# SBUF placement of the pre-norm gain tile and the split first-up weight block, and the order of the three split-precision matmuls in the feed-forward block products

A Trainium2 kernel in raw Bass, reviewed for correctness before it was run.

## The reference

~~~python
import jax, jax.numpy as jnp
from jax import lax
import numpy as np
D_MODEL = 1024
BATCH = 1
SEQ = 512
DEPTH = 1
CHUNK = 64
Q_BLOCK = 128
SB_HEADS = 8
SB_HEAD_DIM = 64
SB_WIDTH = SB_HEADS * SB_HEAD_DIM
RET_HEADS = 4
RET_KEY_DIM = 128
RET_VALUE_DIM = 128
RET_QK_WIDTH = RET_HEADS * RET_KEY_DIM
RET_V_WIDTH = RET_HEADS * RET_VALUE_DIM
D_FF = 4 * D_MODEL
RMS_EPS = 1e-6
GN_EPS = 1e-5
ROPE_BASE = 10000.0
SPLIT_SIZES = (SB_WIDTH, SB_WIDTH, SB_WIDTH,
               RET_QK_WIDTH, RET_QK_WIDTH, RET_V_WIDTH, RET_V_WIDTH,
               D_MODEL, D_MODEL)
SPLIT_POINTS = tuple(int(p) for p in np.cumsum(SPLIT_SIZES)[:-1])
W_IN_COLS = int(sum(SPLIT_SIZES))
kernel_name = "sandwich_macaron_stickbreak_retention_hybrid"
def rms_norm(x, g):
    xf = x.astype(jnp.float32)
    y = xf * lax.rsqrt(jnp.mean(xf * xf, axis=-1, keepdims=True) + RMS_EPS)
    return (y * g.astype(jnp.float32)).astype(x.dtype)
def swiglu(h, w_gate, w_up, w_down):
    return (jax.nn.silu(h @ w_gate) * (h @ w_up)) @ w_down
def rotary(x, pos):
    half = x.shape[-1] // 2
    inv_freq = ROPE_BASE ** (-jnp.arange(half, dtype=jnp.float32) / half)
    ang = pos[:, None] * inv_freq[None, :]
    cos = jnp.cos(ang)[None, :, None, :]
    sin = jnp.sin(ang)[None, :, None, :]
    x1, x2 = x[..., :half], x[..., half:]
    return jnp.concatenate([x1 * cos - x2 * sin, x1 * sin + x2 * cos], axis=-1)
def stick_breaking_attention(q, k, v):
    seq = q.shape[1]
    scale = q.shape[-1] ** -0.5
    outs = []
    for i in range(seq // Q_BLOCK):
        start, end = i * Q_BLOCK, (i + 1) * Q_BLOCK
        qb = q[:, start:end]
        kb = k[:, :end]
        vb = v[:, :end]
        z = jnp.einsum('bqhd,bkhd->bhqk', qb, kb) * scale
        t_pos = start + jnp.arange(Q_BLOCK)
        s_pos = jnp.arange(end)
        causal = s_pos[None, :] < t_pos[:, None]
        log_keep = jnp.where(causal, jax.nn.log_sigmoid(-z), 0.0)
        suffix = lax.cumsum(log_keep, axis=3, reverse=True)
        between = jnp.concatenate(
            [suffix[..., 1:], jnp.zeros_like(suffix[..., :1])], axis=-1)
        w = jnp.where(causal, jnp.exp(jax.nn.log_sigmoid(z) + between), 0.0)
        outs.append(jnp.einsum('bhqk,bkhd->bqhd', w, vb))
    return jnp.concatenate(outs, axis=1)
def retention_chunkwise(q, k, v, log_gamma):
    b, seq, h, dk = q.shape
    dv = v.shape[-1]
    n = seq // CHUNK
    qc = q.reshape(b, n, CHUNK, h, dk)
    kc = k.reshape(b, n, CHUNK, h, dk)
    vc = v.reshape(b, n, CHUNK, h, dv)
    idx = jnp.arange(CHUNK, dtype=jnp.float32)
    diff = idx[:, None] - idx[None, :]
    inner_decay = jnp.where(diff[None] >= 0,
                            jnp.exp(jnp.maximum(diff, 0.0)[None] * log_gamma[:, None, None]),
                            0.0)
    scores = jnp.einsum('bnchd,bnmhd->bnhcm', qc, kc) * inner_decay
    inner = jnp.einsum('bnhcm,bnmhe->bnche', scores, vc)
    k_decay = jnp.exp((CHUNK - 1 - idx)[:, None] * log_gamma[None, :])
    chunk_kv = jnp.einsum('bnmhd,bnmhe->nbhde', kc * k_decay[None, None, :, :, None], vc)
    chunk_decay = jnp.exp(CHUNK * log_gamma)[None, :, None, None]
    def step(state, kv):
        return chunk_decay * state + kv, state
    _, prev_states = lax.scan(step, jnp.zeros((b, h, dk, dv), jnp.float32), chunk_kv)
    q_decay = jnp.exp((idx + 1.0)[:, None] * log_gamma[None, :])
    cross = jnp.einsum('bnchd,nbhde->bnche', qc * q_decay[None, None, :, :, None], prev_states)
    return (inner + cross).reshape(b, seq, h, dv)
def head_group_norm(o):
    mu = jnp.mean(o, axis=-1, keepdims=True)
    var = jnp.mean(jnp.square(o - mu), axis=-1, keepdims=True)
    return (o - mu) * lax.rsqrt(var + GN_EPS)
def setup_inputs(seed: int = 0) -> dict:
    key = jax.random.key(seed)
    ks = jax.random.split(key, 20)
    def dense(k, fan_in, fan_out):
        return jax.random.normal(k, (DEPTH, fan_in, fan_out), jnp.float32) * fan_in ** -0.5
    def gain(k):
        return 1.0 + 0.02 * jax.random.normal(k, (DEPTH, D_MODEL), jnp.float32)
    return {
        "x": jax.random.normal(ks[0], (BATCH, SEQ, D_MODEL), jnp.float32),
        "g_ffn1_pre": gain(ks[1]),
        "g_ffn1_post": gain(ks[2]),
        "w_ffn1_gate": dense(ks[3], D_MODEL, D_FF),
        "w_ffn1_up": dense(ks[4], D_MODEL, D_FF),
        "w_ffn1_down": dense(ks[5], D_FF, D_MODEL),
        "g_mix_pre": gain(ks[6]),
        "w_in": dense(ks[7], D_MODEL, W_IN_COLS),
        "w_proj_sb": dense(ks[8], SB_WIDTH, D_MODEL),
        "w_proj_ret": dense(ks[9], RET_V_WIDTH, D_MODEL),
        "w_out": dense(ks[10], D_MODEL, D_MODEL),
        "g_mix_post": gain(ks[11]),
        "g_ffn2_pre": gain(ks[12]),
        "g_ffn2_post": gain(ks[13]),
        "w_ffn2_gate": dense(ks[14], D_MODEL, D_FF),
        "w_ffn2_up": dense(ks[15], D_MODEL, D_FF),
        "w_ffn2_down": dense(ks[16], D_FF, D_MODEL),
    }
def reference(x, g_ffn1_pre, g_ffn1_post, w_ffn1_gate, w_ffn1_up, w_ffn1_down,
              g_mix_pre, w_in, w_proj_sb, w_proj_ret, w_out, g_mix_post,
              g_ffn2_pre, g_ffn2_post, w_ffn2_gate, w_ffn2_up, w_ffn2_down):
    b, seq, _ = x.shape
    f32 = jnp.float32
    pos = jnp.arange(seq, dtype=f32)
    log_gamma = jnp.log(1.0 - 2.0 ** (-5.0 - jnp.arange(RET_HEADS, dtype=f32)))
    for l in range(DEPTH):
        h = rms_norm(x, g_ffn1_pre[l])
        x = x + 0.5 * rms_norm(swiglu(h, w_ffn1_gate[l], w_ffn1_up[l], w_ffn1_down[l]),
                               g_ffn1_post[l])
        h = rms_norm(x, g_mix_pre[l])
        proj = h @ w_in[l]
        (q_sb, k_sb, v_sb, q_r, k_r, v_r, g_r,
         gate_sb, gate_ret) = jnp.split(proj, SPLIT_POINTS, axis=-1)
        shp_sb = (b, seq, SB_HEADS, SB_HEAD_DIM)
        o_sb = stick_breaking_attention(q_sb.reshape(shp_sb).astype(f32),
                                        k_sb.reshape(shp_sb).astype(f32),
                                        v_sb.reshape(shp_sb).astype(f32))
        o_sb = o_sb.reshape(b, seq, SB_WIDTH).astype(x.dtype)
        shp_qk = (b, seq, RET_HEADS, RET_KEY_DIM)
        qr = rotary(q_r.reshape(shp_qk).astype(f32), pos)
        kr = rotary(k_r.reshape(shp_qk).astype(f32), pos) * RET_KEY_DIM ** -0.5
        vr = v_r.reshape(b, seq, RET_HEADS, RET_VALUE_DIM).astype(f32)
        o_r = head_group_norm(retention_chunkwise(qr, kr, vr, log_gamma))
        o_r = (o_r.reshape(b, seq, RET_V_WIDTH) * jax.nn.silu(g_r.astype(f32))).astype(x.dtype)
        merged = (jax.nn.sigmoid(gate_sb) * (o_sb @ w_proj_sb[l])
                  + jax.nn.sigmoid(gate_ret) * (o_r @ w_proj_ret[l]))
        x = x + rms_norm(merged @ w_out[l], g_mix_post[l])
        h = rms_norm(x, g_ffn2_pre[l])
        x = x + 0.5 * rms_norm(swiglu(h, w_ffn2_gate[l], w_ffn2_up[l], w_ffn2_down[l]),
                               g_ffn2_post[l])
    return x
_drawn_inputs = setup_inputs
def setup_inputs(seed=0):
    import zlib
    import numpy as np
    out = dict(_drawn_inputs(seed))
    spreads = {}
    factors = {'g_ffn1_pre': 2.904,
     'g_ffn1_post': 4.391,
     'g_mix_post': 11.022,
     'g_ffn2_pre': 19.849,
     'g_ffn2_post': 33.831}
    for name, (base, spread) in spreads.items():
        noise = np.random.default_rng([zlib.crc32(name.encode()), seed]).standard_normal(out[name].shape)
        drawn = base * np.exp(spread * noise) if base else spread * noise
        out[name] = __import__('jax').numpy.asarray(drawn.astype(out[name].dtype))
    for name, factor in factors.items():
        out[name] = (out[name] * factor).astype(out[name].dtype)
    return out
~~~

## The kernel before

This version passed the check below.

Parts that the change does not touch are left out, as marked.

~~~python
from contextlib import ExitStack
import numpy as np
import concourse.bass as bass
from concourse import mybir
ALU = mybir.AluOpType
ACT = mybir.ActivationFunctionType
F32 = mybir.dt.float32
F32R = mybir.dt.float32r
P = 128
T = 512
D = 1024
KD = D // P
TT = T // P
FF = 4096
NF = FF // P
SBH, SBD = 8, 64
RH, RD = 4, 128
PAIRS = SBH * SBD // P
RMS_EPS, GN_EPS = 1e-6, 1e-5
ARENA = 212832
UNIT = KD * P
SLOTS = 4
AHEAD = 2
HALF = T // 2
KH = KD // 2
PRODUCTS = 7
NG = NF // 2
PE_ORDER = (1, 2, 6, 7, 5, 4, 3)
SPLIT_ORDER = (1, 2, 7, 6, 5, 4, 3)
DOWN_ORDER = (1, 7, 6, 4, 5, 2, 3)
DOWN_UNITS = 8
CHUNKS = 4
LEFT = 3
PLACE = {7: 0, 5: 1, 4: 2, 3: 3, 1: 4, 2: 5, 6: 6}
RAW11, RAW21, RAW12, RAW22 = range(4)
FIRST_SPLITS = ((RAW11, 0, UNIT), (RAW21, 0, UNIT // 2), (RAW21, UNIT // 2, UNIT // 2), (RAW12, 0, UNIT // 2),
                (RAW12, UNIT // 2, UNIT // 2), (RAW22, 0, UNIT // 2), (RAW22, UNIT // 2, UNIT // 2))
FIRST_FREE = {1: 5, 2: 5, 6: 6}
# ... lines 39 to 44 left out
U_V = U_DOWN1 + PRODUCTS * DOWN_UNITS
U_HEADS = U_V + 8
U_MERGE = U_HEADS + 5 * PAIRS
U_OUT = U_MERGE + 4 * KD
U_UP2 = U_OUT + KD
U_DOWN2 = U_UP2 + PRODUCTS * NG
U_END = U_DOWN2 + PRODUCTS * DOWN_UNITS
# ... lines 52 to 54 left out
C_QSB, C_KSB, C_VSB, C_QR, C_KR, C_VR, C_GR, C_GATE_SB, C_GATE_RET = 0, 4, 8, 12, 16, 20, 24, 28, 36
IDENT, EPS, MEAN, NEG_TRI, NEG_ONES = 0, 128, 130, 258, 386
CONST_COLS = 514
CONST_BYTES = 2080
LINE = 2048
GAP = 512
UP_OFF = 64
# ... lines 62 to 80 left out
FILLS = [("q", 0), ("k", 0)]
for _p in range(PAIRS):
    FILLS += [("qr", _p), ("kr", _p)] + ([("q", _p + 1), ("k", _p + 1)] if _p + 1 < PAIRS else []) + [("g", _p)]
FILL_COL = {"q": C_QSB, "k": C_KSB, "qr": C_QR, "kr": C_KR, "g": C_GR}
SHARE = (15, 13, 11, 9, 6)
def schedule_heads():
# ... lines 87 to 115 left out
    for n in range(len(groups)):
        dealt.append(dealt[-1] + share[n // 2 % len(share)])
    lead, last = 2 * KD + 4, per_pair * PAIRS - 6
    need = (len(FILLS) - 1) * KD
    events, at = fill[:lead], lead
    for n, group in enumerate(groups):
        events += group
        if n < last:
            upto = lead + (need - lead) * dealt[n + 1] // dealt[last]
        elif n < last + 2:
            upto = need + KD // 2 * (n + 1 - last)
        else:
            upto = need + KD + (len(fill) - need - KD) * (n - 1 - last) // (len(groups) - last - 2)
        events += fill[at:upto]
        at = upto
# ... lines 131 to 145 left out
def build(nc, x, gains, w_gate1, w_up1, w_down1, w_in, w_proj_sb, w_proj_ret, w_out,
          w_gate2, w_up2, w_down2, const, decay_t, rope_t, x_mid, out):
    with ExitStack() as ctx:
        base = -(-nc.sbuf_base // 32) * 32
        ctx.enter_context(nc.sbuf_tensor("arena", [P, ARENA // 4], F32))
# ... lines 151 to 155 left out
                top[0] += size
            assert off + size <= ARENA, (name, off + size)
            return nc.alloc_sbuf_tensor_at(name, shape, dt, offset=base + off), off + size
        small_at = ARENA - 5 * 32 - 8 * P - CONST_BYTES
        cst, e = place("cst", [P, CONST_COLS], at=small_at)
        ssq, e = place("ssq", [P, 2 * TT], at=e)
        std, e = place("std", [P, 2 * TT], at=e)
        rstd, e = place("rstd", [P, 2 * TT], at=e)
        v_sum, e = place("v_sum", [P, TT, RH], at=e)
        tri, e = place("tri", [P, 2 * P], F32R, at=e)
        x_tok, _ = place("x_tok", [P, TT, D])
        h_at = top[0]
        h_hi, _ = place("h_hi", [P, KD, T], F32R)
        h_lo, _ = place("h_lo", [P, KD, T], F32R)
        w_raw, _ = place("w_raw", [P, SLOTS, UNIT])
        w_hi, w_lo, u_hi, u_lo, w_sum = [], [], [], [], []
        raster = top[0]
        mix_at = raster + 2 * SLOTS * UNIT * 4 + GAP
        for i in range(PRODUCTS):
            at = raster + 2 * i * UNIT * 4 + (GAP if i >= SLOTS else 0)
            w_hi.append(place(f"w_hi{i}", [P, UNIT], F32R, at=at)[0])
            w_lo.append(place(f"w_lo{i}", [P, UNIT], F32R, at=at + UNIT * 4)[0])
            at = raster + 2 * i * UNIT * 4
            u_hi.append(place(f"u_hi{i}", [P, UNIT], F32R, at=at + UP_OFF)[0])
            at += UNIT * 4
            w_sum.append(place(f"w_sum{i}", [P, UNIT], at=at + UP_OFF)[0])
            u_lo.append(place(f"u_lo{i}", [P, UNIT], F32R, at=at + UP_OFF)[0])
        act_at = raster + 2 * PRODUCTS * UNIT * 4 + GAP
        act, ea = place("act", [P, 2, 2, NG, HALF], at=act_at)
        a22_hi, e = place("a22_hi", [P, KH, HALF], F32R, at=0)
        a22_lo, e = place("a22_lo", [P, KH, HALF], F32R, at=e)
        s4_hi, e = place("s4_hi", [P, KH, HALF], F32R, at=e)
        s4, _ = place("s4", [P, KH, HALF], at=e)
        s4_lo, e = place("s4_lo", [P, KH, HALF], F32R, at=e)
        assert e == h_at
        a1_hi, e = place("a1_hi", [P, KD, HALF], F32R, at=h_at)
        a1_lo, e = place("a1_lo", [P, KD, HALF], F32R, at=e)
        s1_hi, e = place("s1_hi", [P, KH, HALF], F32R, at=e)
        s1, _ = place("s1", [P, KH, HALF], at=e)
        s1_lo, e = place("s1_lo", [P, KH, HALF], F32R, at=e)
        s2_hi, e = place("s2_hi", [P, KH, HALF], F32R, at=e)
        s2, _ = place("s2", [P, KH, HALF], at=e)
        s2_lo, e = place("s2_lo", [P, KH, HALF], F32R, at=e)
        s3_hi, e = place("s3_hi", [P, KH, HALF], F32R, at=ea)
        s3, _ = place("s3", [P, KH, HALF], at=e)
        s3_lo, e = place("s3_lo", [P, KH, HALF], F32R, at=e)
        a1, e1 = place("a1", [P, KD, HALF], at=e)
        m7_c, _ = place("m7_c", [P, T], at=e)
        m1_c, e = place("m1_c", [P, T], at=e1)
        u2_c, e = place("u2_c", [P, T], at=e)
        assert e <= small_at
        d_sum, e = place("d_sum", [P, DOWN_UNITS, UNIT], at=h_at)
        d_m1_raw = [place(f"d_m1_raw{i}", [P, UNIT], at=at)[0] for i, at in
                    enumerate((ea + 3 * UNIT * 4, ea, ea + UNIT * 4, 0))]
        d_t1 = [place(f"d_t1_{q}", [P, UNIT], at=at)[0] for q, at in
                ((4, ea + 3 * UNIT * 4), (5, 2 * UNIT * 4), (6, 3 * UNIT * 4), (7, ea + 4 * UNIT * 4))]
        l_hi, l_lo, e = [], [], mix_at
        for i in range(LEFT):
            l_hi.append(place(f"l_hi{i}", [P, CHUNKS, HALF], F32R, at=e)[0])
            l_lo.append(place(f"l_lo{i}", [P, CHUNKS, HALF], F32R, at=e + UNIT * 4)[0])
            e += 2 * UNIT * 4
        assert e <= act_at
        d_m1, e = place("d_m1", [P, 2, T], at=ea)
        d_m7, e = place("d_m7", [P, 2, T], at=e)
        d_u2, e = place("d_u2", [P, 2, T], at=e)
        xn_m, e = place("xn_m", [P, 2, D], at=e)
        assert e <= small_at
        g_m, e = place("g_m", [P, 2, D], at=act_at + 2 * NG * HALF * 4)
        junk_m, e = place("junk_m", [P, D], at=e)
        quarter = NG * HALF * 4
        g_f, e = place("g_f", [P, 2, D], at=act_at + 4096)
        b22_hi, e = place("b22_hi", [P, UNIT], F32R, at=e)
        a21_hi, e = place("a21_hi", [P, KH, HALF], F32R, at=act_at + quarter + 4096)
        b22_lo, e = place("b22_lo", [P, UNIT], F32R, at=act_at + quarter + 12288)
        a21_lo, e = place("a21_lo", [P, KH, HALF], F32R, at=act_at + 2 * quarter + 4096)
        xn_f, e = place("xn_f", [P, 2, D], at=act_at + 3 * quarter + 4096)
        junk_f, e = place("junk_f", [P, D], at=e)
        assert e <= ea
        decay, e = place("decay", [P, RH, T], at=mix_at)
        rope, e = place("rope", [P, 2, T], at=e)
        region = e
        assert region % GAP == 0
        en = region + 6 * D * 4
        sp_hi, e2 = place("sp_hi", [P, 2, T], F32R, at=0)
        sp_lo, e2 = place("sp_lo", [P, 2, T], F32R, at=e2)
        gn_c, e2 = place("gn_c", [P, T], at=e2)
        cum_hi, e2 = place("cum_hi", [P, 2, 2, T - P], F32R, at=e2)
        assert e2 <= TT * D * 4
        sp, e3 = place("sp", [P, 2, T], at=region)
        wt, e3 = place("wt", [P, 4, T], at=e3)
        gn_t, e3 = place("gn_t", [P, T], at=e3)
        cum_lo, e3 = place("cum_lo", [P, 2, 2, T - P], F32R, at=e3)
        cum, e3 = place("cum", [P, 2, T - P], at=e3)
        assert e3 <= en
        v_sb, e3 = place("v_sb", [P, TT, T], at=en)
        v_r, e3 = place("v_r", [P, TT, T], at=e3)
        qk_hi, e3 = place("qk_hi", [P, 2, 2, T], F32R, at=e3)
        qk_lo, e3 = place("qk_lo", [P, 2, 2, T], F32R, at=e3)
        qk_r, e3 = place("qk_r", [P, 2, T], at=e3)
        g_r, e3 = place("g_r", [P, T], at=e3)
        proj_t, e3 = place("proj_t", [P, T], at=e3)
        oe = (small_at - 4 * PAIRS * T * 4) // GAP * GAP
        assert e3 <= oe, (e3, oe)
        o_sb_hi, e4 = place("o_sb_hi", [P, PAIRS, T], F32R, at=oe)
        o_sb_lo, e4 = place("o_sb_lo", [P, PAIRS, T], F32R, at=e4)
        o_r_hi, e4 = place("o_r_hi", [P, RH, T], F32R, at=e4)
        gn_l, _ = place("gn_l", [P, RH, T], at=e4)
        o_r_lo, e4 = place("o_r_lo", [P, RH, T], F32R, at=e4)
        sig, e6 = place("sig", [P, 4, T], at=region)
        tm, e6 = place("tm", [P, 2, 2, T], at=e6)
        assert e6 <= en
        m_hi, e5 = place("m_hi", [P, KD, T], F32R, at=en)
        m_lo, e5 = place("m_lo", [P, KD, T], F32R, at=e5)
        assert e5 <= oe, (e5, oe)
        ps = ctx.enter_context(nc.psum_tensor("ps", [P, 8, T], F32))
        def sem(name):
            return ctx.enter_context(nc.semaphore(name))
        raw_full = [sem(f"raw_full{i}") for i in range(SLOTS)]
        w_hi_done, w_lo_done, unit_done = sem("w_hi_done"), sem("w_lo_done"), sem("unit_done")
        ident_in, const_in, tables_in = sem("ident_in"), sem("const_in"), sem("tables_in")
        x_in = [sem(f"x_in{t}") for t in range(TT)]
        g_in = [sem(f"g_in{i}") for i in range(6)]
        y_ready, y_squared, y_std, y_rstd, y_scaled, x_done = (
            sem("y_ready"), sem("y_squared"), sem("y_std"), sem("y_rstd"), sem("y_scaled"), sem("x_done"))
        x_squared, x_std, x_rstd, xn_done, xt_done, h_hi_done, h_lo_done = (
            sem("x_squared"), sem("x_std"), sem("x_rstd"), sem("xn_done"), sem("xt_done"), sem("h_hi_done"),
            sem("h_lo_done"))
        silu_done, a_done = sem("silu_done"), sem("a_done")
        f_sum, l_hi_done, l_lo_done = sem("f_sum"), sem("l_hi_done"), sem("l_lo_done")
        r_load = [sem(f"r_load{q}") for q in range(DOWN_UNITS)]
        r_full = [sem(f"r_full{q}") for q in range(DOWN_UNITS)]
        y_squared_first, y_first = sem("y_squared_first"), sem("y_first")
        m1_in = [sem(f"m1_in{i}") for i in range(SLOTS)]
        t1_made = sem("t1_made")
        r_neg, d_copied, d_summed, y_half, m1_added = (
            sem("r_neg"), sem("d_copied"), sem("d_summed"), sem("y_half"), sem("m1_added"))
        xn_first, xt_first, hi_first, lo_first, w_head_hi, w_head_lo = (
            sem("xn_first"), sem("xt_first"), sem("hi_first"), sem("lo_first"), sem("w_head_hi"), sem("w_head_lo"))
        a1_kept, comb_done, s_hi_done, s_lo_done = sem("a1_kept"), sem("comb_done"), sem("s_hi_done"), sem("s_lo_done")
        t_done, copied, summed = sem("t_done"), sem("copied"), sem("summed")
        x_left = [sem("x_left0"), sem("x_left1")]
        v_ready, v_copied = sem("v_ready"), sem("v_copied")
        q_hi_done, q_lo_done, rope_mul, rope_done, g_copied = (
            sem("q_hi_done"), sem("q_lo_done"), sem("rope_mul"), sem("rope_done"), sem("g_copied"))
# ... lines 300 to 330 left out
        O_SB, O_RET, FILL = 4, 5, 6
        GATE_BANK = (6, 7)
        G_PRE1, G_POST1, G_PRE_MIX, G_POST_MIX, G_PRE2, G_POST2 = range(6)
        G_TILE = (g_f[:, 0, :], g_m[:, 0, :], g_m[:, 1, :], g_f[:, 0, :], g_f[:, 1, :], g_m[:, 0, :])
        XN, JUNK = (xn_f, xn_m, xn_f), (junk_f, junk_m, junk_f)
        B_UP, B_M2, B_DOWN = (0, 1), 2, 3
        B_GATE, B_FIRST_UP = ((4, 1), (0, 1)), (2, 3)
        LAST = SLOTS
# ... lines 339 to 354 left out
        def channels_of(half):
            return slice(half * KH, (half + 1) * KH)
        def pair_cols(tile):
            return tile[:, :].rearrange("p (f t) -> p f t", f=2)
# ... lines 359 to 363 left out
        SUM_AT = (0, 2, 3, 5, 6, 7, 8, 9, 12, 13, 14, 15, 18, 19, 20, 21)
# ... lines 365 to 373 left out
        N_T = 4 * (NG - 1)
        T_ORDER = (7, 6, 4, 5)
        N_SUMS = 3 * (NG - 1)
        FIRST_AT = {RAW11: (u_hi[PLACE[1]], u_lo[PLACE[1]]), RAW21: (u_hi[PLACE[2]], u_lo[PLACE[2]]),
                    RAW12: (u_hi[PLACE[6]], u_lo[PLACE[6]]), RAW22: (b22_hi, b22_lo)}
        block = ctx.enter_context(nc.Block())
        @block.sync
        def _(sp_eng):
# ... lines 382 to 391 left out
            def ffn_loads(fi, u0, wg, wu, wd, x_src):
                ud = u0 + PRODUCTS * NG
                def block(slot, p):
                    w = wg if slot in (RAW11, RAW21) else wu
                    d0 = 0 if slot in (RAW11, RAW12) else KH
                    return w.rearrange("(k p) c -> p k c", p=P)[:, d0:d0 + KH, bass.ts(p, 2 * P)]
                def fetch(slot, src, used=None):
                    if used is not None:
# ... lines 400 to 518 left out
        def _(pe):
            def evacuated(f):
                kind, p = FILLS[f]
                if kind in ("q", "k"):
                    pe.wait_ge(q_lo_done, 2 * p + "qk".index(kind) + 1)
                elif kind in ("qr", "kr"):
                    pe.wait_ge(rope_mul, 3 * (2 * p + ("qr", "kr").index(kind)) + 3)
                else:
                    pe.wait_ge(g_copied, p + 1)
            def bank_read(i):
                tile = score_tiles[i]
                if tile[1] < 2:
                    pe.wait_ge(w_raw_done, sb_tiles.index(tile) + 1)
                else:
                    pe.wait_ge(w_ret, ret_tiles.index(tile) + 1)
            def product(bank, w_at, src_hi, src_lo, first, last, out_cols=slice(0, T)):
                (slot, col) = w_at
                wh, wl = w_hi[slot][:, col:col + P], w_lo[slot][:, col:col + P]
                pe.matmul(ps[:, bank, out_cols], wh, src_hi, start=first, stop=False)
                pe.matmul(ps[:, bank, out_cols], wh, src_lo, start=False, stop=False)
                return pe.matmul(ps[:, bank, out_cols], wl, src_hi, start=False, stop=last)
            def row_product(bank, s_hi, s_lo, slot, col, first, last):
                wh, wl = w_hi[slot][:, col:col + T], w_lo[slot][:, col:col + T]
                pe.matmul(ps[:, bank, :], s_hi, wh, start=first, stop=False)
                pe.matmul(ps[:, bank, :], s_hi, wl, start=False, stop=False)
                return pe.matmul(ps[:, bank, :], s_lo, wh, start=False, stop=last)
            def unit(u, slot, bank, hi, lo, nk=KD):
                pe.wait_ge(w_lo_done, u + 1)
                for k in range(nk):
                    last = product(bank, (slot, k * P), hi[:, k, :], lo[:, k, :], k == 0, k == nk - 1)
                last.then_inc(unit_done, 1)
            def transposed(n, t):
                pe.wait_ge(xn_done, TT * n + t + 1)
                for k in range(KD):
                    mm = pe.transpose(ps[:, tile_bank(n, t, k // KH), tok(k % KH)], XN[n][:, t % 2, k * P:(k + 1) * P],
                                      c(IDENT))
                mm.then_inc(xt_done, 1)
            def turn_identity(count):
                for _ in range(count):
                    pe.transpose(ps[:, 5, 0:P], c(IDENT), c(IDENT))
            def transposed_half(t, half):
                pe.wait_ge(xn_done if half else xn_first, t + 1)
                for k in range(KH):
                    mm = pe.transpose(ps[:, 2 * t + half, tok(k)], XN[0][:, t, (half * KH + k) * P:(half * KH + k + 1) * P],
                                      c(IDENT))
                mm.then_inc(xt_done if half else xt_first, 1)
            def first_gate_head():
                pe.wait_ge(lo_first, 2)
                wh, wl = FIRST_AT[RAW11]
                for part in range(2):
                    if part == 0:
                        pe.wait_ge(w_head_lo, 1)
                    else:
                        pe.wait_ge(w_lo_done, U_UP1 + 1)
                    for f in range(2):
                        o = ps[:, B_GATE[0][0], f * HALF:(f + 1) * HALF]
                        for k in (2 * part, 2 * part + 1):
                            cols = slice((2 * k + f) * P, (2 * k + f + 1) * P)
                            pe.matmul(o, wh[:, cols], A11[0][:, k, :], start=f == 0 and k == 0, stop=False,
                                      skip_group_check=True)
                            pe.matmul(o, wh[:, cols], A11[1][:, k, :], start=False, stop=False, skip_group_check=True)
                            mm = pe.matmul(o, wl[:, cols], A11[0][:, k, :], start=False, stop=False,
                                           skip_group_check=True)
                mm.then_inc(unit_done, 1)
            def blocks(bank, weights, hi, lo, first, last):
                for f in range(2):
                    o = ps[:, bank, f * HALF:(f + 1) * HALF]
                    for k in range(KH):
                        col = (2 * k + f) * P
                        wh, wl = weights[0][:, col:col + P], weights[1][:, col:col + P]
                        pe.matmul(o, wh, hi[:, k, :], start=first and f == 0 and k == 0, stop=False,
                                  skip_group_check=True)
                        pe.matmul(o, wh, lo[:, k, :], start=False, stop=False, skip_group_check=True)
                        mm = pe.matmul(o, wl, hi[:, k, :], start=False, stop=last and k == KH - 1,
                                       skip_group_check=True)
                return mm
            A11, A12 = (a1_hi[:, 0:KH], a1_lo[:, 0:KH]), (a1_hi[:, KH:KD], a1_lo[:, KH:KD])
            A21, A22 = (a21_hi, a21_lo), (a22_hi, a22_lo)
            def product_of(m, bank):
                stream = {1: A11, 2: A12, 3: (s4_hi, s4_lo), 4: A22, 5: (s1_hi, s1_lo), 6: (s2_hi, s2_lo),
                          7: (s3_hi, s3_lo)}[m]
                blocks(bank, (u_hi[PLACE[m]], u_lo[PLACE[m]]), *stream, m in (1, 2, 7), m in (2, 3, 4)
                       ).then_inc(unit_done, 1)
            def first_gate(fi, u0, half, d):
                if half == 0:
                    pe.wait_ge(w_lo_done, u0 + (1, 3)[d])
                    if d == 0:
                        pe.wait_ge(a1_kept, 2 * fi + 1)
                    if d == 0 or fi == 0:
                        pe.wait_ge(h_lo_done, 2 * TT * fi + 2)
                elif d == 0:
                    pe.wait_ge(h_lo_done, 2 * TT * fi + TT)
                mm = blocks(B_GATE[fi][half], FIRST_AT[(RAW11, RAW21)[d]], *((A11, A12), (A21, A22))[half][d], d == 0, d == 1)
                if half == 0 or d == 1:
                    mm.then_inc(unit_done, 1)
            def first_up(fi, u0, half, d):
                if half == 0:
                    pe.wait_ge(w_lo_done, u0 + (5, 7)[d])
                    if d == 0:
                        pe.wait_ge(a1_kept, 2 * fi + 2)
                blocks(B_FIRST_UP[half], FIRST_AT[(RAW12, RAW22)[d]], *((A11, A12), (A21, A22))[half][d], d == 0, d == 1
                       ).then_inc(unit_done, 1)
            def pair(fi, u0, p, par, second=False):
                b0, c0, n0 = fi * NF, fi * N_SUMS - 3, u0
                bank = B_UP[par]
                pe.wait_ge(w_lo_done, p * PRODUCTS + (n0 + 1))
                if second:
                    pe.wait_ge(silu_done, 2 * NG * fi + 2)
                else:
                    pe.wait_ge(a_done, p * 2 + (b0 - 2))
                product_of(1, bank)
                pe.wait_ge(w_lo_done, p * PRODUCTS + (n0 + 2))
                if second:
                    pe.wait_ge(a_done, b0 + 1)
                else:
                    pe.wait_ge(summed, p * 3 + (c0 - 2))
                product_of(2, B_M2)
                pe.wait_ge(w_lo_done, p * PRODUCTS + (n0 + 4))
                pe.wait_ge(copied, p * 3 + (c0 + 1))
                if second:
                    pe.wait_ge(s_lo_done, 4 * fi + 1)
                product_of(6, bank)
                if second:
                    pe.wait_ge(s_lo_done, 4 * fi + 2)
                    pe.wait_ge(a_done, b0 + 2)
                else:
                    pe.wait_ge(summed, p * 3 + c0)
                product_of(7, B_DOWN)
                pe.wait_ge(w_lo_done, p * PRODUCTS + (n0 + 5))
                pe.wait_ge(copied, p * 3 + (c0 + 2))
                if second:
                    pe.wait_ge(s_lo_done, 4 * fi + 3)
                product_of(5, bank)
                pe.wait_ge(w_lo_done, p * PRODUCTS + (n0 + 6))
                pe.wait_ge(copied, p * 3 + (c0 + 3))
                product_of(4, B_DOWN)
                pe.wait_ge(w_lo_done, p * PRODUCTS + (n0 + 7))
                pe.wait_ge(summed, p * 3 + (c0 + 2))
                if second:
                    pe.wait_ge(s_lo_done, 4 * fi + 4)
                product_of(3, bank)
            def up_rest(fi, u0):
                for d in range(2):
                    first_gate(fi, u0, 1, d)
# ... lines 663 to 665 left out
                with pe.Fori(1, NG // 2) as turn:
                    i = turn * 2
                    for j in range(2):
                        pair(fi, u0, i + j, j)
            def down_unit(fi, ud, u, tiles=(0, 1), last=False):
                ph, q = divmod(u, DOWN_UNITS)
                m, n = DOWN_ORDER[ph], u // 2
                wh, wl, lh, ll = w_hi[u % SLOTS], w_lo[u % SLOTS], l_hi[n % LEFT], l_lo[n % LEFT]
                first = m in (1, 7, 6) and q == 0
                for g in range(2):
                    cols = slice(g * T, (g + 1) * T)
                    for tile in tiles:
                        o, at = ps[:, down_banks(m)[tile], :], slice(tile * P, (tile + 1) * P)
                        sh, sl = lh[:, 2 * (q % 2) + g, at], ll[:, 2 * (q % 2) + g, at]
                        pe.matmul(o, sh, wh[:, cols], start=first and g == 0, stop=False, skip_group_check=True)
                        pe.matmul(o, sh, wl[:, cols], start=False, stop=False, skip_group_check=True)
                        mm = pe.matmul(o, sl, wh[:, cols], start=False, stop=last and g == 1, skip_group_check=True)
                return mm
            def down(fi, u0, between):
                ud = u0 + PRODUCTS * NG
                for n in range(PRODUCTS * CHUNKS):
# ... lines 687 to 700 left out
                    if n < PRODUCTS * CHUNKS - 1:
                        for u in (2 * n, 2 * n + 1):
                            pe.wait_ge(w_lo_done, ud + u + 1)
                            down_unit(fi, ud, u, last=m in (3, 4) and u % DOWN_UNITS == DOWN_UNITS - 1
                                      ).then_inc(unit_done, 1)
                    else:
# ... lines 707 to 736 left out
            def values_sb(t):
# ... lines 738 to 748 left out
                if t < TT - 1:
                    mm.then_inc(v_ready, 1)
            def values_r(j, tiles, last):
                u = U_V + 4 + j
                pe.wait_ge(w_lo_done, u + 1)
                for kk in range(2):
                    k = 2 * j + kk
                    for t in tiles:
                        mm = row_product(2 * t + 1, h_hi[:, k, tok(t)], h_lo[:, k, tok(t)], v_slot(4 + j), kk * T,
                                         k == 0, k == KD - 1)
                        if k == KD - 1 and t < TT - 1:
                            mm.then_inc(v_ready, 1)
                if last:
                    mm.then_inc(unit_done, 1)
            values_sb(0)
# ... lines 764 to 777 left out
            for ev in events:
# ... lines 779 to 793 left out
                elif ev[0] == "z":
                    p, hh, b = ev[1]
                    W = T - b * P
# ... lines 797 to 818 left out
                elif ev[0] == "s":
                    p, hh, b = ev[1]
                    W = T - b * P
                    zi = score_tiles.index(ev[1])
                    pe.wait_ge(sp_hi_done, ns + 1)
                    pe.matmul(ps[:, zi % 4, 0:W], tri[:, 0:P], sp_hi[:, hh, 0:W], start=False, stop=True,
                              skip_group_check=True)
                    pe.wait_ge(sp_lo_done, ns + 1)
                    mm = pe.matmul(ps[:, zi % 4, 0:W], tri[:, 0:P], sp_lo[:, hh, 0:W], start=False, stop=True,
                                   skip_group_check=True)
                    if b < TT - 1:
                        later = slice(b * P, T - P)
                        pe.wait_ge(cum_lo_done, cum_count(ns - 2))
                        pe.matmul(ps[:, zi % 4, P:W], tri[:, P:2 * P], cum_hi[:, hh, (b + 1) % 2, later],
                                  start=False, stop=True, skip_group_check=True)
                        mm = pe.matmul(ps[:, zi % 4, P:W], tri[:, P:2 * P], cum_lo[:, hh, (b + 1) % 2, later],
                                       start=False, stop=True, skip_group_check=True)
                    mm.then_inc(s_done, 1)
                    ns += 1
                elif ev[0] == "o":
                    p, hh, b = ev[1]
                    W = T - b * P
# ... lines 841 to 852 left out
                    pe.matmul(o, vv, wt[:, no % 4, 0:W], start=(b == TT - 1), stop=True,
                              skip_group_check=True).then_inc(o_done, 1)
                    no += 1
                elif ev[0] == "gate":
# ... lines 857 to 868 left out
            def merge(d, par, waits, first=0):
                for j, (hi, lo, nk) in enumerate(((h_hi, h_lo, KD), (h_hi, h_lo, KD),
                                                  (o_sb_hi, o_sb_lo, PAIRS), (o_r_hi, o_r_lo, RH))):
                    if j < first:
# ... lines 873 to 877 left out
                    if not waits and par == 0 and j == 3:
                        pe.wait_ge(or_lo_done, RH)
                    unit(d * 4 + U_MERGE + j, j, merge_bank(par, j), hi, lo, nk)
            merge(0, 0, False, first=2)
            merge(1, 1, False)
# ... lines 883 to 931 left out
        def _(act_eng):
# ... lines 933 to 1002 left out
            def comb_hi(fi, m):
                hi, whole = {6: (s2_hi, s2), 7: (s3_hi, s3), 5: (s1_hi, s1), 3: (s4_hi, s4)}[m]
                act_eng.wait_ge(comb_done, 8 * fi + {7: 5, 6: 6, 3: 7, 5: 8}[m])
                act_eng.activation(hi[:, :, :], whole[:, :, :], ACT.Copy).then_inc(s_hi_done, 1)
            def weights_hi(fi, u0, p, m):
                slot = PLACE[m]
# ... lines 1009 to 1057 left out
            def ffn(fi, u0, between):
                ud = u0 + PRODUCTS * NG
                c0 = N_SUMS * fi - 3
                def turn_of(p, par, last=False, first=False):
                    if first:
                        keep_m1(fi, u0, p, par)
# ... lines 1064 to 1071 left out
                    if first:
                        keep_m7(fi, u0, p)
                    if not last:
                        weights_hi(fi, u0, p + 1, 1)
                    if not first:
                        keep_u2(fi, u0, p, par)
                    if last:
                        chunk_hi(fi, ud, 0)
                    else:
                        weights_hi(fi, u0, p + 1, 2)
                    if not first:
                        keep_m7(fi, u0, p)
                    if last:
                        unit_hi(fi, ud, 0)
                        chunk_hi(fi, ud, 1)
# ... lines 1087 to 1229 left out
            for ev in chain_first(events):
# ... lines 1231 to 1244 left out
                elif ev[0] == "z":
                    p, hh, b = ev[1]
                    W = T - b * P
# ... lines 1248 to 1264 left out
                elif ev[0] == "split" and ev[1][1] == 0:
                    b = ev[1][2]
                    W = T - b * P
# ... lines 1268 to 1280 left out
                elif ev[0] == "s":
                    p, hh, b = ev[1]
                    W = T - b * P
# ... lines 1284 to 1361 left out
        def _(dve):
# ... lines 1363 to 1420 left out
            def stream_lo(n, t):
                dve.wait_ge(h_hi_done, TT * n + t + 1)
                if n == 1 or t < 2:
                    hi, lo = (h_hi, h_lo) if n == 1 else (a1_hi, a1_lo)
                    dve.tensor_tensor(lo[:, :, tok(t)], bank_pair(t).rearrange("p b (k c) -> p (b k) c", c=P),
                                      hi[:, :, tok(t)].bitcast(F32), ALU.subtract).then_inc(h_lo_done, 1)
                else:
                    dve.tensor_tensor(a21_lo[:, :, tok(t - 2)], block_of(n, t, 0), a21_hi[:, :, tok(t - 2)].bitcast(F32),
# ... lines 1429 to 1433 left out
            def stream_sums(n, t):
                made_before = 4 * n + 4 * (t - 2)
                dve.wait_ge(a1_kept, n + t - 1)
                dve.tensor_tensor(half(s3, t), a1[:, 0:KH, tok(t - 2)], block_of(n, t, 0), ALU.subtract).then_inc(comb_done, 1)
                dve.wait_ge(comb_done, made_before + 1)
                dve.tensor_tensor(half(s2, t), block_of(n, t, 1), half(s3, t), ALU.subtract).then_inc(comb_done, 1)
                if n:
                    dve.wait_ge(x_left[1], 32)
                dve.wait_ge(comb_done, made_before + 2)
                dve.tensor_tensor(half(s4, t), a1[:, KH:KD, tok(t - 2)], half(s2, t), ALU.subtract).then_inc(comb_done, 1)
                dve.tensor_tensor(half(s1, t), half(s2, t), a1[:, 0:KH, tok(t - 2)], ALU.add).then_inc(comb_done, 1)
            def comb_lo(fi, m):
                dve.wait_ge(s_hi_done, 4 * fi + (6, 7, 5, 3).index(m) + 1)
                hi, lo, whole = {6: (s2_hi, s2_lo, s2), 7: (s3_hi, s3_lo, s3), 5: (s1_hi, s1_lo, s1),
                                 3: (s4_hi, s4_lo, s4)}[m]
                if m in (6, 7):
                    dve.wait_ge(comb_done, 8 * fi + 8)
                dve.tensor_tensor(lo[:, :, :], whole[:, :, :], hi[:, :, :].bitcast(F32), ALU.subtract
                                  ).then_inc(s_lo_done, 1)
            def weights_lo(fi, u0, p, m):
# ... lines 1454 to 1463 left out
            def first_lo(u0, i):
                raw, c0, cols = FIRST_SPLITS[i]
                if u0 == U_UP1 and i == 0:
                    c0, cols = UNIT // 2, UNIT // 2
                hi, lo = FIRST_AT[raw]
                dve.wait_ge(w_hi_done, u0 + i + 1)
                dve.tensor_tensor(lo[:, c0:c0 + cols], w_raw[:, raw, c0:c0 + cols], hi[:, c0:c0 + cols].bitcast(F32),
                                  ALU.subtract).then_inc(w_lo_done, 1)
            def free(u0, p, m):
# ... lines 1473 to 1524 left out
            def ffn(fi, u0, between):
                ud = u0 + PRODUCTS * NG
                c0, s0 = N_SUMS * fi - 3, 2 * NG * fi
                def turn_of(p, par, last=False, first=False):
                    if not first:
                        weights_lo(fi, u0, p, 6)
# ... lines 1531 to 1538 left out
                    weights_lo(fi, u0, p, 3)
                    if not last:
                        weights_lo(fi, u0, p + 1, 1)
                        weights_lo(fi, u0, p + 1, 2)
                        if first:
                            up_second(u0, p, par, p * 3 + (c0 + 3))
                        sum_t3(fi, u0, p + 1)
                    if last:
                        chunk_lo(fi, 0)
                        unit_lo(ud, 0)
                    if not first:
                        up_second(u0, p, par, p * 3 + (c0 + 3))
                    if last:
                        unit_lo(ud, 1)
                        sum_t1_down(fi, ud, 0)
                    else:
                        sum_t2(fi, u0, p + 1)
                    gate_second(u0, p)
                    if last:
                        chunk_lo(fi, 1)
                        sum_t1_down(fi, ud, 1)
# ... lines 1560 to 1740 left out
            for ev in chain_first(events):
# ... lines 1742 to 1745 left out
                if ev[0] == "mm" and ev[2] == KD - 1:
# ... lines 1747 to 1759 left out
                    elif kind in ("qr", "kr"):
# ... lines 1761 to 1763 left out
                        wait(dve, z_ready, 12 * s)
                        lo, hi = slice(0, RD // 2), slice(RD // 2, RD)
                        dve.tensor_tensor(qk_r[:, j, :], bank, rope[:, 0, :], ALU.mult).then_inc(rope_mul, 1)
                        dve.tensor_tensor(proj_t[lo, :], ps[hi, FILL + f % 2, :], rope[hi, 1, :], ALU.mult
                                          ).then_inc(rope_mul, 1)
                        dve.tensor_tensor(proj_t[hi, :], ps[lo, FILL + f % 2, :], rope[lo, 1, :], ALU.mult
                                          ).then_inc(rope_mul, 1)
                        dve.wait_ge(rope_mul, 3 * nrope + 3)
# ... lines 1772 to 1774 left out
                elif ev[0] == "z":
                    p, hh, b = ev[1]
                    W = T - b * P
# ... lines 1778 to 1790 left out
                elif ev[0] == "split" and ev[1][1] == 0:
                    b = ev[1][2]
                    W = T - b * P
# ... lines 1794 to 1922 left out
_WEIGHTS = ("w_ffn1_gate", "w_ffn1_up", "w_ffn1_down", "w_in", "w_proj_sb", "w_proj_ret", "w_out",
            "w_ffn2_gate", "w_ffn2_up", "w_ffn2_down")
_GAINS = ("g_ffn1_pre", "g_ffn1_post", "g_mix_pre", "g_mix_post", "g_ffn2_pre", "g_ffn2_post")
def kernel(**inputs):
# ... lines 1927 to 1930 left out
    def give(name, a):
        a = np.ascontiguousarray(a)
        arrays[name] = a
        aps[name] = nc.dram_tensor(name, a.shape, F32, kind="ExternalInput").ap()
# ... lines 1935 to 1938 left out
    x_mid = nc.dram_tensor("x_mid", (T, D), F32, kind="Internal").ap()
    out = nc.dram_tensor("out", (T, D), F32, kind="ExternalOutput").ap()
# ... lines 1941 to 1945 left out
~~~

## The change

The change moves the hi and lo halves of the fourth first-pair weight block (`b22_hi`, `b22_lo`) so that they sit at the same address phase as the other block operands, `UP_OFF` past a raster multiple. The gain tile `g_f` moves down by `GAP` so that the block still fits inside its quarter of `act`. In `blocks`, the low weight part now multiplies first, and the high part then serves the high and low streams back to back. The product computed is meant to stay the same.

~~~diff
--- before.py
+++ after.py
@@ -222,12 +222,12 @@
         assert e <= small_at
         g_m, e = place("g_m", [P, 2, D], at=act_at + 2 * NG * HALF * 4)
         junk_m, e = place("junk_m", [P, D], at=e)
         quarter = NG * HALF * 4
-        g_f, e = place("g_f", [P, 2, D], at=act_at + 4096)
-        b22_hi, e = place("b22_hi", [P, UNIT], F32R, at=e)
+        g_f, e = place("g_f", [P, 2, D], at=act_at + 4096 - GAP)
+        b22_hi, e = place("b22_hi", [P, UNIT], F32R, at=e + UP_OFF)
         a21_hi, e = place("a21_hi", [P, KH, HALF], F32R, at=act_at + quarter + 4096)
-        b22_lo, e = place("b22_lo", [P, UNIT], F32R, at=act_at + quarter + 12288)
+        b22_lo, e = place("b22_lo", [P, UNIT], F32R, at=act_at + quarter + 12288 - GAP + UP_OFF)
         a21_lo, e = place("a21_lo", [P, KH, HALF], F32R, at=act_at + 2 * quarter + 4096)
         xn_f, e = place("xn_f", [P, 2, D], at=act_at + 3 * quarter + 4096)
         junk_f, e = place("junk_f", [P, D], at=e)
         assert e <= ea
@@ -585,12 +585,12 @@
                     o = ps[:, bank, f * HALF:(f + 1) * HALF]
                     for k in range(KH):
                         col = (2 * k + f) * P
                         wh, wl = weights[0][:, col:col + P], weights[1][:, col:col + P]
-                        pe.matmul(o, wh, hi[:, k, :], start=first and f == 0 and k == 0, stop=False,
+                        pe.matmul(o, wl, hi[:, k, :], start=first and f == 0 and k == 0, stop=False,
                                   skip_group_check=True)
-                        pe.matmul(o, wh, lo[:, k, :], start=False, stop=False, skip_group_check=True)
-                        mm = pe.matmul(o, wl, hi[:, k, :], start=False, stop=last and k == KH - 1,
+                        pe.matmul(o, wh, hi[:, k, :], start=False, stop=False, skip_group_check=True)
+                        mm = pe.matmul(o, wh, lo[:, k, :], start=False, stop=last and k == KH - 1,
                                        skip_group_check=True)
                 return mm
             A11, A12 = (a1_hi[:, 0:KH], a1_lo[:, 0:KH]), (a1_hi[:, KH:KD], a1_lo[:, KH:KD])
             A21, A22 = (a21_hi, a21_lo), (a22_hi, a22_lo)
~~~

## The check

The check is the build for the chip, then a run in the instruction-level simulator with its race detector on. The run must end, and the outputs must be finite and agree with the reference within bounds. The ways it can end:

A. it passes
B. a data race: two accesses to the same memory (SBUF, PSUM or DRAM) that nothing orders, a PSUM bank conflict among them
C. a semaphore race: a wait that different increments can meet, or an increment or clear that is not ordered with a wait and can change what the wait sees
D. deadlock or hang: instructions wait on each other for ever, whether the build finds the cycle, the simulator stops, or the run times out
E. NaN or inf turns up in an output or on the way
F. wrong values: finite, but they differ from the reference by more than the check allows
G. a read of memory that was never written or still holds another tile's data, or an access out of bounds
H. the build refuses the kernel: no space, an operand or instruction that the hardware rules do not allow, or a check of the builder such as low-precision accumulation
I. the chip stops the program with an error

## The review, before the run

**Matmul order in `blocks`.** The group still opens once, with `start=first and f == 0 and k == 0`, now on the `wl` product.
- The second half (`f == 1`) finds its bits cleared by that start and overwrites. This agrees with the Trainium skill page "PSUM — Partial Sum Buffer", where a start clears the whole bank in the written quadrants.
- `mm` is still the last matmul, so `unit_done` still means that all three terms finished.
- `wl` is read earlier, but each caller waits for `w_lo_done` before `blocks`. `hi` is covered by the `h_lo_done` or `s_lo_done` waits.
- The same three terms are summed, so only rounding changes. `first_gate_head` is untouched. Safe.

**Addresses, in bytes per partition.** `x_tok` 0..16384, `h_hi` and `h_lo` to 49152, `w_raw` to 65536, so `raster` = 65536. Then `mix_at` = 98816, `act_at` = 123392, `ea` = 188928 and `quarter` = 16384.

| Tile | Before | After |
|---|---|---|
| `g_f[:,0]` | 127488..131584 | 126976..131072 |
| `g_f[:,1]` | 131584..135680 | 131072..135168 |
| `b22_hi` | 135680..139776 | 135232..139328 |
| `b22_lo` | 152064..156160 | 151616..155712 |

All starts are 4-byte aligned and everything stays inside the arena. `g_f` and `b22_hi` do not meet, and `b22_lo` ends before `g_m` at 156160.

**Against `act`.** `g_f[:,0]` now also covers half of row 3 of quarter 0, and the two `b22` tiles touch row 11 of their quarters. Those rows are written by pairs 3 and 11. By then the pre-norm, the transposes and all four first blocks have been consumed through `xn_done`, `h_lo_done` and the first-pair matmuls. Safe.

**Against the mixer's merge buffers.** This is the doubtful place. `region` = 98816 + 8192 + 4096 = 111104 and `en` = 135680.
- `sig` is 111104..119296 and `tm` is 119296..127488.
- The old `g_f` was 127488..135680. `sig`, `tm` and `g_f` therefore filled the `6 * D * 4` bytes of `region` exactly, with `m_hi` beginning where `g_f` ended.
- The new `g_f[:,0]` starts at 126976, so its first 128 gains lie on `tm[:, 1, 1, 384:512]`.
- `G_TILE` puts `G_POST_MIX` in `g_f[:, 0, :]`. That gain must arrive after attention (it shares bytes with `cum_lo`) and before the post-mix norm.
- Under the old layout the load needed no order against the merge. If it is issued while odd merge turns still use `tm[:, 1]`, the DMA write and the compute accesses to `tm` are unordered.
- The only placement check here, `assert e6 <= en`, says nothing about `g_f`.
- The load's wait is not in the shown lines. Only a wait that covers the last merge turn would make it safe.

**`g_f[:,1]` against `cum_lo`.** `cum_lo` is 125440..131584. `G_PRE2` now touches its last 512 bytes, where before it touched only `cum`. A load gated on the end of attention covers this.

**`b22_lo` against the output projection.** `m_hi` is 135680..152064 and `m_lo` is 152064..168448.
- Before, `b22_lo` lay on `m_lo[:, 0:2]` only. Now its first 448 bytes lie on `m_hi[:, 7, 400:512]`.
- That is the last contraction slice and the last token tile. If the projection runs slice by slice, PE reads it at the very end, whereas slices 0 and 1 are read early.
- The fourth block's split for the second FFN uses none of the w slots 0..3, so it may run while the projection finishes. A wait that was enough for slices 0 and 1 does not cover slice 7.

**Semaphores and uninitialised reads.** No count or wait changed. Every moved tile is still written in full before it is read.

**Least trust:** `g_f` at `act_at + 4096 - GAP`, which shares 512 bytes with `tm` during the merge. The move of `b22_lo` onto the tail of `m_hi` comes second. Either would be reported as unordered accesses before wrong values were compared.

Chances: A 0.29, B 0.57, C 0.01, D 0.01, E 0.01, F 0.08, G 0.02, H 0.01, I 0.00.

Forecast: B.

## The result

The version read memory that it had not written, or went out of bounds.

~~~text
RuntimeError: Attempt to read data for sbuf tensor m_hi_168 (id: 126) accessed memory that's potentially conflicting with
  - b22_lo_139 (line 158, 
~~~

## The repair

A later version passed the same check. Against the failing version:

~~~diff
--- before.py
+++ after.py
@@ -257,20 +257,20 @@
         oe = (small_at - 4 * PAIRS * T * 4) // GAP * GAP
         assert e3 <= oe, (e3, oe)
         o_sb_hi, e4 = place("o_sb_hi", [P, PAIRS, T], F32R, at=oe)
         o_sb_lo, e4 = place("o_sb_lo", [P, PAIRS, T], F32R, at=e4)
         o_r_hi, e4 = place("o_r_hi", [P, RH, T], F32R, at=e4)
         gn_l, _ = place("gn_l", [P, RH, T], at=e4)
         o_r_lo, e4 = place("o_r_lo", [P, RH, T], F32R, at=e4)
         sig, e6 = place("sig", [P, 4, T], at=region)
         tm, e6 = place("tm", [P, 2, 2, T], at=e6)
-        assert e6 <= en
-        m_hi, e5 = place("m_hi", [P, KD, T], F32R, at=en)
+        assert e6 <= en - GAP
+        m_hi, e5 = place("m_hi", [P, KD, T], F32R, at=en - GAP)
         m_lo, e5 = place("m_lo", [P, KD, T], F32R, at=e5)
         assert e5 <= oe, (e5, oe)
         ps = ctx.enter_context(nc.psum_tensor("ps", [P, 8, T], F32))
         def sem(name):
             return ctx.enter_context(nc.semaphore(name))
         raw_full = [sem(f"raw_full{i}") for i in range(SLOTS)]
         w_hi_done, w_lo_done, unit_done = sem("w_hi_done"), sem("w_lo_done"), sem("unit_done")
         ident_in, const_in, tables_in = sem("ident_in"), sem("const_in"), sem("tables_in")
         x_in = [sem(f"x_in{t}") for t in range(TT)]
~~~

## Why

**The overlap.** Three placements decide it, in bytes per partition after `base`.

- The changed line is `b22_lo, e = place("b22_lo", [P, UNIT], F32R, at=act_at + quarter + 12288 - GAP + UP_OFF)`. With `act_at` = 123392 and `quarter` = 16384, the tile is 151616..155712.
- `m_hi` was still placed `at=en`, with `en` = `region + 6 * D * 4` = 135680. It is 135680..152064, and `m_lo` is 152064..168448.
- The two tiles share 151616..152064. That is 448 bytes, or `m_hi[:, 7, 400:512]`.

In the version that passed, `b22_lo` began at 152064, exactly where `m_hi` ended, so of `m_hi` and `m_lo` it covered only `m_lo[:, 0:2]`. The change moved it back 448 bytes across that border.

**The order of events.** The tool names a read of `m_hi` whose bytes conflict with `b22_lo`. The simulator refuses a read of bytes that another tile has taken over. "line 158" is the `return nc.alloc_sbuf_tensor_at(...)` line in `place`, so it marks the allocation and not the write.

The only shown writer of `b22_lo` is `first_lo`, through `hi, lo = FIRST_AT[raw]`. Its `RAW22` piece starting at column 0 covers the shared bytes. The first FFN's copy cannot be the one named: `v_r` (143872..152064) later covers the same bytes. The second FFN's split must therefore have written there before the last read of `m_hi` slice 7.

**Why slices 0 and 1 were harmless.** The output projection has `KD` units, and `w_lo_done` counts weight units in order. The second FFN's `first_lo` therefore follows the split of the last projection unit. If the projection rotates through the `SLOTS` = 4 weight slots, and takes one contraction slice per unit, that split waits for PE to finish the fourth unit. Slices 0 to 3 are then dead, and slice 7 is not. The projection's lines are left out, so this step is inferred.

**The repair.** `m_hi, e5 = place("m_hi", [P, KD, T], F32R, at=en - GAP)` removes the fault. `m_hi` becomes 135168..151552, and `m_lo`, placed after it, becomes 151552..167936. `b22_lo` at 151616 now starts 64 bytes past the end of `m_hi`. It lies on `m_lo[:, 0:2]` and on `m_lo[:, 2, 0:16]`. In the same way `b22_hi` now covers most of `m_hi[:, 0:2]` and `m_hi[:, 2, 0:16]`.

This is a cure, because the late slice no longer shares bytes with the early write. The aliasing with early slices stays, and the passing run accepts it. `cum` ends at 134656, so lowering `m_hi` does not reach it.

`assert e6 <= en - GAP` only guards the new lower bound. `tm` ends at 127488, so it held either way.

**What has nothing to do with it.** The matmul order in `blocks` is untouched by the repair and passes. So does `g_f` at `act_at + 4096 - GAP`: its 512-byte overlap with `tm[:, 1, 1, 384:512]` is still there in the version that passed.

**Not settled.** The message is cut off after its first entry, so further conflicting tiles may have been listed. It does not name the engine that read `m_hi`. PE in the output projection is the likely one.

## On a chip

By the shown code it can fail there too: a DVE write of `b22_lo` that lands before PE reads `m_hi[:, 7, 400:512]` would put small weight residuals in place of merged activations, giving finite wrong values for tokens 400 to 511. No chip run is shown.

## The review in hindsight

The review found the exact bytes: "Now its first 448 bytes lie on `m_hi[:, 7, 400:512]`." It also gave the right reason, that a wait sufficient for slices 0 and 1 does not cover slice 7. It then ranked this second and chose B, with G at 0.02.

The step that closed G was "Every moved tile is still written in full before it is read." That looks only at reads of the moved tiles. The tile at risk was the one moved onto: `m_hi` is read after `b22_lo` has taken its bytes, and the simulator refuses such a read. The review instead assumed that "Either would be reported as unordered accesses".

The ranking was also wrong. The overlap of `g_f` with `tm` remains in the repaired version, which passes. For `b22_lo`, the shown constants already pointed to an early write: `SLOTS` = 4, `KD` = 8, and a split destination outside the slots `w_hi[0..3]`. For `g_f`, the order of the load lay in lines left out.

## What to carry to other kernels

When a hand-placed SBUF tile moves by even a few hundred bytes, list what it overlaps at both edges before and after. A border that two tiles met exactly may have been the only thing keeping an early write off a late-read slice. Ask which slice of the neighbour is now covered and when it is last read, because an order that suffices for the first slices need not cover the last. If a neighbour has to move as well, as `m_hi` did in the repair, list its overlaps again in the same way. An overwrite of live data can be refused at the read, before any race is reported.
